# A change to a kernel

A Trainium2 kernel in raw Bass. Each change is traced through the code before it is run; then its result is given, and at the end why.

## The inputs

From the reference program:

~~~python
D_MODEL = 2048
BATCH = 1
SEQ = 256
DEPTH = 2
DEC_BATCH = 8
DEC_SEQ = 1
PAST_LEN = 2048
PAGE_SIZE = 128
N_EVEN = (DEPTH + 1) // 2
N_ODD = DEPTH // 2
N_HEADS = 16
HEAD_DIM = 96
KV_HEADS = 4
HPG = N_HEADS // KV_HEADS
ATT_W = N_HEADS * HEAD_DIM
KVW = 2 * KV_HEADS * HEAD_DIM
CMP_BLOCK = 32
SEL_BLOCK = 64
SEL_RATIO = SEL_BLOCK // CMP_BLOCK
TOP_K = 16
WINDOW = 512
SEL_QBLK = 32
WIN_QBLK = 128
ROPE_THETA = 10000.0
SCALE = HEAD_DIM ** -0.5
FORCE = 1e9
NEG = -1e30
CONV_CH = D_MODEL // 4
CONV_W = 31
POOL_CH = D_MODEL // 4
POOL_WINDOWS = (2, 4, 8, 16)
POOL_GROUPS = len(POOL_WINDOWS)
POOL_GC = POOL_CH // POOL_GROUPS
POOL_STATE = max(POOL_WINDOWS) - 1
SGU_CH = D_MODEL - POOL_CH
SGU_GROUPS = 4
SGU_GC = SGU_CH // SGU_GROUPS
CHUNK = 128
D_FF = 4 * D_MODEL
ALPHA = (2 * DEPTH) ** 0.25
BETA = (8 * DEPTH) ** -0.25
LN_EPS = 1e-5
EVEN_IN = ATT_W + 3 * KVW + 3 * N_HEADS + 2 * CONV_CH
EVEN_CAT = ATT_W + CONV_CH
ODD_IN = POOL_CH + 2 * SGU_CH
~~~

The reference program's inputs, by name, type and shape:

~~~text
x_prompt: float32 [1, 256, 2048]
x_sample: float32 [8, 1, 2048]
cache_cmp_kv: float32 [1, 160, 128, 2, 4, 96]
cache_sel_kv: float32 [1, 160, 128, 2, 4, 96]
cache_win_kv: float32 [1, 8, 512, 2, 4, 96]
state_conv: float32 [1, 8, 30, 512]
state_pool: float32 [1, 8, 15, 512]
page_table: int32 [8, 16]
w_in_even: float32 [1, 2048, 4912]
w_out_even: float32 [1, 2048, 2048]
cmp_pe_k: float32 [1, 32, 96]
cmp_pe_v: float32 [1, 32, 96]
cmp_w_k: float32 [1, 96, 96]
cmp_w_v: float32 [1, 96, 96]
conv_w: float32 [1, 31, 512]
conv_b: float32 [1, 512]
conv_ln_g: float32 [1, 512]
conv_ln_b: float32 [1, 512]
w_in_odd: float32 [1, 2048, 3584]
w_out_odd: float32 [1, 2048, 2048]
pool_w: float32 [1, 4, 128, 128]
pool_scale: float32 [1, 512]
sgu_ln_g: float32 [1, 1536]
sgu_ln_b: float32 [1, 1536]
sgu_w: float32 [1, 4, 128, 128]
sgu_b: float32 [1, 4, 128]
mlp_w1: float32 [2, 2048, 8192]
mlp_w2: float32 [2, 8192, 2048]
ln_mix_g: float32 [2, 2048]
ln_mix_b: float32 [2, 2048]
ln_ffn_g: float32 [2, 2048]
ln_ffn_b: float32 [2, 2048]
~~~

## The kernel

This version passes the check below. Parts that the changes do not touch are left out, as marked.

~~~python
import numpy as np
import concourse.bass as bass
from concourse import mybir
from concourse.alu_op_type import AluOpType as ALU
from contextlib import ExitStack
from collections import namedtuple
from itertools import islice
F32 = mybir.dt.float32
F32R = mybir.dt.float32r
I32 = mybir.dt.int32
ACT = mybir.ActivationFunctionType
AX = mybir.AxisListType
D = 2048
SEQ = 256
NB = 8
NT = SEQ + NB
KT = D // 128
HEADS, HD, KVH = 16, 96, 4
HPG = HEADS // KVH
ATT = HEADS * HD
KVW = 2 * KVH * HD
KW = KVH * HD
PAGES = 16
NCB = 64
CONV_W = 31
# ... lines 26 to 32 left out
G_EIN, G_EOUT, G_MLP0, G_OIN, G_OOUT, G_MLP1, G_END = 0, 10, 14, 46, 53, 57, 89
PIECE = 4 * 512
CONST = dict(ident=128, ones=128, gsum=128, blkz=64, cosp=96, sinp=96, coss=48, sins=48, causal=256,
             cmpadd=16, cmpmul=16, tril=128, poolr=64, rmask=8, pick=160, hsel=4, strip=4)
PARAM = dict(ln=8 * 16, cw=4 * CONV_W, cb=4, clg=4, clb=4, psc=4, wck=HD, wcv=HD)
# ... lines 38 to 44 left out
POFF, NPARAM = offsets(PARAM)
SEMS = """const_in x_in x_hi x_ready raw0 raw1 raw2 raw3 hi_ready lo_ready piece_done bank_done bank_free
pg0 pg1 pg2 pg3 ptab_in page_ready page_reduced pg_evac sum_mm sum_copied ck_mm ck_copied tok_pair tok_copied ts_ready ts_copied
gate_tr gate_copied conv_in rows_mm rows_copied rope_done kv_rot q_tr qz_done cmp_mm cmp_p cmp_gs pick_done imp_read lift_done pc_tr pc_copied
# ... lines 49 to 55 stand in the diff
win_out odd_in pin_done u_done gelu_v vtr vcopied vn_done wst_done mix_mm mix_ev pool_d pool_mm sgs_tr sgs_done
std_in std_out padded stored x_out dve_step act_step""".split()
Semaphores = namedtuple("Semaphores", SEMS)
def build(nc, io):
    with ExitStack() as ctx:
        base = nc.sbuf_base + (-nc.sbuf_base) % 32
        room = (nc.sbuf_usable_end - base) // 128 * 128 - 128
        ctx.enter_context(nc.sbuf_tensor("whole_buffer", [128, room // 4], F32))
        class Region:
            def __init__(self, start, end):
                self.next, self.end, self.at = start, end, {}
            def __call__(self, name, shape, dt=F32):
# ... lines 68 to 70 left out
                self.at[name] = self.next
                self.next += size + (-size) % 32
                assert self.next <= self.end, (name, "over by", self.next - self.end)
                return nc.alloc_sbuf_tensor_at(name, shape, dt, offset=base + self.at[name])
        new = Region(0, room)
        const = new("const", [128, NCONST])
        param = new("param", [128, NPARAM])
        x = new("x", [128, KT, NT])
        stage = new("stage", [128, 4, NT])
        mean = new("mean", [128, NT])
        rstd = new("rstd", [128, NT])
        wraw = new("wraw", [128, 4, PIECE])
        region_c = new.next
        whi = new("whi", [128, 2, PIECE], F32R)
        wlo = new("wlo", [128, 2, PIECE], F32R)
# ... lines 86 to 98 left out
        hg = a("hg", [128, 5, NT])
# ... lines 100 to 116 left out
        sumk = nc.alloc_sbuf_tensor_at("sumk", [HD, 4 * NCB], F32, offset=base + new.at["rstd"])
        unew = nc.alloc_sbuf_tensor_at("unew", [128, 4, NB], F32, offset=base + new.at["mean"])
        swin = nc.alloc_sbuf_tensor_at("swin", [128, 512], F32, offset=base + early.at["rtmp"])
        late = Region(a.at["page"] + 4 * KVW * 4, a.at["page"] + 8 * KVW * 4)
        uext = late("uext", [128, 4, SEQ + CONV_W - 1])
        usx = late("usx", [128, 4, NB, CONV_W])
        rows = late("rows", [128, 6, HD])
        rt = late("rt", [128, NB * CONV_W])
        orow = late("orow", [128, HD])
        small = Region(new.at["rstd"], new.at["rstd"] + 1024)
# ... lines 127 to 132 left out
        srow = b("srow", [128, 2112])
        pts = b("pts", [128, PAGES, 128])
        cprod = b("cprod", [128, 2, KVW])
        pc = b("pc", [128, 2, 16, 8])
        pct = b("pct", [128, 2, 128])
        sumr = b("sumr", [HD, KVH, 32])
        cvblk = b("cvblk", [128, KW])
        otmp = b("otmp", [128, KW])
        sump = b("sump", [HD, 32])
        ckp = b("ckp", [HD, 32])
        cmpa = nc.alloc_sbuf_tensor_at("cmpa", [128, 32, 32], F32, offset=base + b.at["srow"])
        cmpb = nc.alloc_sbuf_tensor_at("cmpb", [128, 32, 32], F32, offset=base + b.at["srow"] + 4096)
        tri = nc.alloc_sbuf_tensor_at("tri", [128, 32, 32], F32, offset=base + b.at["pts"])
        cvb = nc.alloc_sbuf_tensor_at("cvb", [NCB, 2, KW], F32, offset=base + b.at["pts"] + 4096)
        st_q = nc.alloc_sbuf_tensor_at("st_q", [128, 2, HPG, HD], F32, offset=base + b.at["cprod"])
# ... lines 148 to 153 stand in the diff
        pp0 = c2("pp0", [128, 512])
        ktp = c2("ktp", [HD, 2, 2, SEQ])
        ptp = c2("ptp", [128, 2, 512])
# ... lines 157 to 159 left out
        ocs = hg[0:HD, 4, 0:128]
        psums = nc.alloc_sbuf_tensor_at("psums", [128, KW], F32, offset=base + a.at["hg"] + NT * 4)
        stp = hg[:, 4, 136:264]
# ... lines 163 to 170 left out
        pext = o("pext", [128, 4, 15 + SEQ])
        psx = o("psx", [128, 4, NB, 16])
# ... lines 173 to 182 left out
        w1s = o("w1s", [128, SEQ + 15])
        w2s = o("w2s", [128, SEQ + 15])
        w3s = o("w3s", [128, NB])
        psa = ctx.enter_context(nc.psum_tensor("psa", [128, 4, 512], F32))
# ... lines 187 to 190 left out
        kin = [s.k0, s.k1, s.k2, s.k3]
        kin_p = [s.kq0, s.kq1, s.kq2, s.kq3]
        vin_p = [s.vq0, s.vq1, s.vq2, s.vq3, s.vq4]
        vin = [s.v0, s.v1, s.v2, s.v3, s.v4]
        def C(name, lo=0, hi=None, parts=128):
            return const[0:parts, OFF[name] + lo:OFF[name] + (CONST[name] if hi is None else hi)]
        def Pm(name, lo=0, hi=None, parts=128):
            return param[0:parts, POFF[name] + lo:POFF[name] + (PARAM[name] if hi is None else hi)]
        ident = C("ident")
# ... lines 200 to 207 left out
        def _(sp):
            def weights(G, p):
                if not (isinstance(G, int) and G == 0):
                    sp.wait_ge(s.lo_ready, 4 * G + p - 3)
                sp.dma_start(wraw[:, p, :], io.w[bass.ds(G, 1), p].rearrange("a q n -> q (a n)")).then_inc(raw[p], 16)
            def pages(j, r):
                ids = [sp.value_load(ptab[0:1, bass.ds(j * PAGES + 2 * r + q, 1)], min_val=0, max_val=io.cmp.shape[0] - 1)
                       for q in range(2)]
                if not (isinstance(j, int) and j == 0 and r < 4):
                    sp.wait_ge(s.page_reduced, j * 16 + 2 * r - 6)
                for q in range(2):
                    sp.dma_start(page[:, 2 * (r % 4) + q, :], io.cmp[bass.ds(ids[q], 1)].rearrange("a q n -> q (a n)"))\
                        .then_inc(pg[r % 4], 16)
            sp.dma_start(x[:].rearrange("p k t -> p (k t)"), io.x).then_inc(s.x_in, 16)
            for p in range(4):
                weights(0, p)
            sp.wait_ge(s.ptab_in, 16)
# ... lines 225 to 228 left out
            with sp.Fori(1, NB) as j:
# ... lines 230 to 235 left out
            def page_id(r, q):
                return sp.value_load(ptab[0:1, PAGES * r + q:PAGES * r + q + 1], min_val=0, max_val=io.cmp.shape[0] - 1)
            for u in range(40):
                if u < 4:
                    sp.wait_ge(s.lo_ready, 4 * (G_EOUT - 1) + u + 1)
# ... lines 241 to 247 stand in the diff
                    i = page_id(r, 4 * c + q)
                    sp.dma_start(kbuf[:, u % 4, q, :], io.selk[bass.ds(i, 1)].rearrange("a d n -> d (a n)")).then_inc(kin[u % 4], 16)
            for u in range(40):
                if u < 5:
                    sp.wait_ge(s.k_used, (37, 38, 39, 39, 40)[u])
# ... lines 253 to 265 stand in the diff
            with sp.Fori(G_EOUT + 1, G_END) as G:
                for p in range(4):
                    weights(G, p)
            for i in range(4):
                sp.wait_ge(s.ln_x, 3 * KT + 4 * i + 4)
                sp.dma_start(io.o_x[:, 4 * i * NT:(4 * i + 4) * NT], x[:, 4 * i:4 * i + 4, :].rearrange("p k t -> p (k t)"))\
                    .then_inc(s.x_out, 16)
            sp.wait_ge(s.x_out, 64)
        @block.gpsimd
        def _(pool):
            pool.dma_start(ptab[:], io.ptab).then_inc(s.ptab_in, 16)
            pool.dma_start(const[:], io.const).then_inc(s.const_in, 16)
            pool.dma_start(param[:], io.param).then_inc(s.const_in, 16)
# ... lines 279 to 286 stand in the diff
                pool.dma_start(bass.AP(io.o_kv_s.tensor, 128 * n, [[3 * KVW, NB], [512, m], [1, 128]]),
                               tsam[32 * n + 24:32 * n + 32, 3:3 + m, :]).then_inc(s.stored, 16)
            pool.wait_ge(s.rope_done, 1)
            pool.dma_start(io.o_rot[0], rows[:, 2, :]).then_inc(s.stored, 16)
            pool.dma_start(io.o_rot[1], rows[:, 3, :]).then_inc(s.stored, 16)
            pool.wait_ge(s.bank_done, 4 * G_EOUT)
            pool.dma_start(tri[:].rearrange("p a b -> p (a b)"), io.tri).then_inc(s.tri_in, 16)
            pool.wait_ge(s.kv_rot, 2)
            pool.wait_ge(s.tok_copied, 15)
# ... lines 296 to 301 stand in the diff
                pool.dma_start(kbuf[:, u % 4, 3, :], io.selk[bass.ds(i, 1)].rearrange("a d n -> d (a n)")).then_inc(kin_p[u % 4], 16)
            for u in range(8, 40):
# ... lines 304 to 322 stand in the diff
            pool.dma_start(lng[:], bass.AP(io.sgulg.tensor, 0, [[0, 128], [1, 1536]])).then_inc(s.odd_in, 16)
            pool.dma_start(lnb[:], bass.AP(io.sgulb.tensor, 0, [[0, 128], [1, 1536]])).then_inc(s.odd_in, 16)
# ... lines 325 to 336 stand in the diff
            mm = nc.tensor.matmul
            def group(G, hi, lo, xbase=None, hooks=None):
                nt = tiles(G)
                for p in range(4):
# ... lines 341 to 343 left out
                    for n in range(nt):
                        if p == 0 and not (isinstance(G, int) and G == 0):
                            pe.wait_ge(s.bank_free, 4 * G - 3 + n)
                        for kk in range(4):
# ... lines 348 to 351 left out
                            mm(out, wh, hi[:, k, :], start=(k == 0), stop=False)
                            mm(out, wh, lo[:, k, :], start=False, stop=False)
                            last = mm(out, wl, hi[:, k, :], start=False, stop=(k == KT - 1))
# ... lines 355 to 395 left out
            def compress_keys(j):
                pe.wait_ge(s.sum_copied, j)
                mm(psm[0:HD, 3, 0:256], Pm("wck", parts=HD), sumk[:], start=True, stop=True).then_inc(s.ck_mm, 1)
# ... lines 399 to 417 left out
            def gates():
# ... lines 419 to 422 left out
                mm(psm[0:32, 0, 96:144], hg[0:48, 4, NT - 32:NT], ident[0:48, 0:48], start=True, stop=True).then_inc(s.gate_tr, 1)
# ... lines 424 to 462 left out
            def query_hooks(p, n):
# ... lines 464 to 479 left out
                if p == 3:
                    pe.wait_ge(s.lift_done, 1)
                    pe.wait_ge(s.rows_copied, 1)
                    mm(psm[:, 1, 0:NCB], C("gsum"), plift[:], start=True, stop=True).then_inc(s.cmp_gs, 1)
                    nc.tensor.transpose(psm[0:NCB, 2, 0:128], pcmp[:], ident).then_inc(s.pc_tr, 1)
            group(9, xhi, xlo, None, query_hooks)
            def keys(u):
                c, r = divmod(u, 8)
                pe.wait_ge(kin[u % 4], k_landed(u))
# ... lines 489 to 492 left out
                if r == 0:
                    if c < 2:
                        pe.wait_ge(s.bank_free, 4 * (G_EOUT - 1) + c + 1)
                    else:
                        pe.wait_ge(s.k_evac, c - 1)
                for g in range(KVH):
                    last = mm(psa[32 * g:32 * g + 32, c % 2, :], qzr[:, r, 32 * g:32 * g + 32],
                              kbuf[:, u % 4, :, g * 128:(g + 1) * 128], start=(r == 0), stop=(r == NB - 1))
                last.then_inc(s.k_used, 1)
            def values(u):
                pe.wait_ge(vin[u % 5], v_landed(u))
                if u >= 8:
                    pe.wait_ge(vin_p[u % 5], 16 * (u // 5 - (0 if u % 5 > 2 else 1)))
# ... lines 506 to 513 left out
                    pe.wait_ge(s.o_half, phase - 1)
                if u >= 8 and r == 0:
                    pe.wait_ge(s.t_cp, sel_event + c + 1)
                bank = psm[:, 3, :] if phase % 2 == 0 else psa[:, 1, :]
                d = HD * (r % 4)
                for q in range(4):
                    for g in range(KVH):
                        p_t = ptw[:, q, 32 * g:32 * g + 32] if u < 8 else pts[:, 4 * c + q, 32 * g:32 * g + 32]
                        last = mm(bank[32 * g:32 * g + 32, d:d + HD], p_t, vbuf[:, u % 5, q, g * HD:(g + 1) * HD],
                                  start=(q == 0 and c == 0), stop=(q == 3 and (u < 8 or c == 3)), skip_group_check=True)
                last.then_inc(s.v_used, 1)
            key_units, value_units = iter(range(40)), iter(range(40))
            flips = {"n": 0}
            def flip_bank():
                if flips["n"] >= 2:
                    pe.wait_ge(s.t_cp, flips["n"] - 1)
# ... lines 530 to 533 left out
            def flip_queries(g, t, src):
                out = flip_bank()
                for h in range(HPG):
                    last = nc.tensor.transpose(out[0:HD, 128 * h:128 * h + 128], src[:, h * HD:(h + 1) * HD], ident)
                flipped(last)
            def plain_queries(g):
                for t in range(2):
                    flip_queries(g, t, tok[:, t, Q0 + g * KW:Q0 + (g + 1) * KW])
# ... lines 542 to 545 left out
            def prompt_keys(g):
                out = flip_bank()
                for kind, off in enumerate((KS0, KWN0)):
                    for t in range(2):
                        last = nc.tensor.transpose(out[0:HD, 256 * kind + 128 * t:256 * kind + 128 * t + 128],
                                                   tok[:, t, off + g * HD:off + (g + 1) * HD], ident)
                flipped(last)
            def block_scores(g):
                pe.wait_ge(s.t_cp, 2 * g + 2)
                if g == 0:
                    pe.wait_ge(s.pk_copied2, 1)
                    pe.wait_ge(s.bank_free, 4 * G_EOUT)
# ... lines 558 to 624 left out
            for g in range(KVH):
                for t in range(2):
                    if g or t:
                        pe.wait_ge(s.o_read, 2 * g + t)
                    mm(psm[:, 2, 0:KW], pct[32 * g:32 * g + 32, t, :], cvblk[32 * g:32 * g + 32, :], start=True, stop=True).then_inc(s.pv_mm, 1)
# ... lines 630 to 663 left out
            for i in range(26):
# ... lines 665 to 681 left out
                if i == 2:
# ... lines 683 to 685 left out
                    for n in range(4):
                        last = nc.tensor.transpose(out[:, 128 * n:128 * n + 128], swin[:, 128 * n:128 * n + 128], ident)
                    flipped(last)
                if i == 13:
                    sel_event = flips["n"]
                    for c in range(4):
# ... lines 692 to 699 stand in the diff
                    for n in range(4):
                        last = mm(psa[:, 0, 0:NT], ones, stage[:, n, :], start=(n == 0), stop=(n == 3))
                    last.then_inc(s.conv_mean, 1)
                if i == 15:
                    for n in range(4):
                        pe.wait_ge(s.conv_sq, n + 1)
                        last = mm(psa[:, 0, 0:NT], ones, hg[:, n, :], start=(n == 0), stop=(n == 3))
                    last.then_inc(s.conv_var, 1)
# ... lines 708 to 719 left out
            nc.tensor.transpose(psm[:, 0, 0:HD], ocs, ident[0:HD, 0:HD]).then_inc(s.ot_tr, 1)
# ... lines 721 to 724 left out
            for k in range(12):
                if k >= 2:
                    pe.wait_ge(s.cat_src, k - 1)
                bank = 1 + k % 2
# ... lines 729 to 735 left out
            def mean_hook(L):
                def hook(p, n):
                    if p == 0 and n == 3:
                        pe.wait_ge(s.ln_sum, L + 1)
                        mm(psm[:, 0, 0:NT], ones, s1[:], start=True, stop=True).then_inc(s.ln_mean, 1)
                return hook
            def norm(L):
# ... lines 743 to 748 left out
                mm(psm[:, 1, 0:NT], ones, sq[:, KT - 1, :], start=False, stop=True).then_inc(s.ln_tot, 1)
# ... lines 750 to 792 left out
            for g in range(4):
# ... lines 794 to 796 left out
                mm(psm[:, 3, 0:NT], pw[:, g, :], stage[:, g, :], start=True, stop=True).then_inc(s.pool_mm, 1)
# ... lines 798 to 816 left out
        def _(act):
            A = nc.scalar.activation
            def split(G, p):
# ... lines 820 to 827 left out
                A(whi[:, p % 2, :], wraw[:, p, :], ACT.Copy).then_inc(s.hi_ready, 1)
# ... lines 829 to 841 left out
            def page_out(j):
# ... lines 843 to 845 left out
                A(psums[:], psm[:, 2, 0:KW], ACT.Copy).then_inc(s.pg_evac, 1)
# ... lines 847 to 862 left out
            def ts_copy(j):
                act.wait_ge(s.ts_ready, j)
                A(tsam[:, bass.ds(j - 1, 1), :], psm[:, 1, 0:128].rearrange("p (a n) -> p a n", a=1), ACT.Copy).then_inc(s.ts_copied, 1)
# ... lines 866 to 884 left out
            A(hg[0:48, 4, :], psa[0:48, 2, 0:NT], ACT.Sigmoid).then_inc(s.bank_free, 1)
            def glu_a(n, bank, G):
                act.wait_ge(s.bank_done, 4 * G + bank + 1)
                A(uext[:, n, CONV_W - 1:], psa[:, bank, 0:SEQ], ACT.Copy).then_inc(s.act_step, 1)
# ... lines 889 to 908 left out
            A(hg[:, 0, :], psa[:, 3, 0:NT], ACT.Sigmoid).then_inc(s.bank_free, 1)
# ... lines 910 to 912 left out
            for n in range(3):
                act.wait_ge(s.bank_done, 37 + n + (n == 2))
                A(hg[:, 1 + n, :], psa[:, n, 0:NT], ACT.Sigmoid).then_inc(s.bank_free, 1 if n < 2 else 2)
# ... lines 916 to 943 left out
            for r in range(NB):
                act.wait_ge(s.cv_mm, r + 1)
                A(cvb[:, r % 2, :], psm[0:NCB, 3, 0:KW], ACT.Copy).then_inc(s.cv_copied, 1)
# ... lines 947 to 959 left out
            for i in range(25):
# ... lines 961 to 999 left out
                if i == 14:
                    for n in range(4):
                        act.wait_ge(s.conv_y, n + 1)
                        A(hg[:, n, :], stage[:, n, :], ACT.Square).then_inc(s.conv_sq, 1)
                if i == 16:
                    root(1, rstd[:])
                if i == 17:
                    for n in range(4):
                        act.wait_ge(s.conv_y, 4 + n + 1)
                        A(hg[:, n, :], stage[:, n, :], ACT.Sigmoid).then_inc(s.conv_sig, 1)
# ... lines 1010 to 1013 left out
            act.wait_ge(s.conv_z, 1)
            for i in range(4):
                A(xhi[:, 12 + i, :], stage[:, i, :], ACT.Copy).then_inc(s.cat_hi, 1)
            for i in range(12):
                cat_high(i, i)
                if i == 3:
                    act.wait_ge(s.pv_mm, 32)
                    split(G_EOUT, 0)
            split(G_EOUT, 1)
            def residual(i):
                A(yacc[:, bass.ds(4 * i, 4), :], x[:, bass.ds(4 * i, 4), :], ACT.Copy, scale=ALPHA).then_inc(s.y_init, 1)
            def first_groups(G0, n):
                later(G0)
                act.wait_ge(s.stored, 16 * n)
                for i in range(4):
                    residual(i)
                split(G0 + 1, 0)
                split(G0 + 1, 1)
                with act.Fori(G0 + 1, G0 + 3) as G:
# ... lines 1033 to 1039 stand in the diff
                for i in range(3):
                    act.wait_ge(s.ln_cent, 4 * L + i + 1)
                    A(sq[:, 4 * i:4 * i + 4, :], yacc[:, 4 * i:4 * i + 4, :], ACT.Square).then_inc(s.ln_sq, 1)
                if L < 3:
# ... lines 1044 to 1058 left out
            def hidden(G0, f, hb, start=False):
                with act.Fori(0, 4) as g:
# ... lines 1061 to 1066 left out
                    for n in range(5):
# ... lines 1068 to 1074 left out
                        if n >= 1:
                            act.wait_ge(s.sq_done, hb - 1 + 4 * m + n)
                            A(hhi[:, bass.ds(4 * g + n - 1, 1), :], stage[:, n - 1:n, :], ACT.Copy).then_inc(s.hh_done, 1)
# ... lines 1078 to 1092 left out
                    split(G + 1, 1)
                norm(L)
            norm(0)
# ... lines 1096 to 1102 stand in the diff
                A(pext[:, n, 15:], psa[:, n, 0:SEQ], ACT.Copy).then_inc(s.pin_done, 1)
                A(psx[:, n, :, 15:16], psa[:, n, SEQ:NT].rearrange("p (b a) -> p b a", a=1), ACT.Copy).then_inc(s.bank_free, 1)
            split(G_OIN + 1, 1)
            with act.Fori(0, 3) as g:
# ... lines 1107 to 1109 left out
                for n in range(4):
                    act.wait_ge(s.bank_done, 4 * G + n + 1)
                    A(ub[:, bass.ds(4 * g + n, 1), :], psa[:, n:n + 1, 0:NT], ACT.Gelu_apprx_tanh).then_inc(s.bank_free, 1)
# ... lines 1113 to 1122 left out
                split(G + 1, 1)
            root(4, bst[:, 0:8, 7])
            root(5, bst[0:NB, 8:12, 7])
# ... lines 1126 to 1132 stand in the diff
        def _(dve):
            V = nc.vector
            steps = {"n": 0, "roots": 0}
# ... lines 1136 to 1140 left out
            def step(ins):
                steps["n"] += 1
                ins.then_inc(s.dve_step, 1)
                dve.wait_ge(s.dve_step, steps["n"])
            def split(G, p):
                dve.wait_ge(s.hi_ready, 4 * G + p + 1)
                V.tensor_tensor(wlo[:, p % 2, :], wraw[:, p, :], whi[:, p % 2, :].bitcast(F32), ALU.subtract).then_inc(s.lo_ready, 1)
# ... lines 1148 to 1153 left out
            def page_scale(j, r):
                dve.wait_ge(pg[r % 4], j * 64 + 32 * (r // 4 + 1))
                for q in range(2):
                    v = page[:, (2 * r + q) % 8, :].rearrange("p (a g d) -> p a g d", a=2, g=KVH)
                    V.tensor_tensor(v, v, bc(pe_rep[:].rearrange("p a (g d) -> p a g d", g=1), 128, 2, KVH, HD), ALU.mult)\
                        .then_inc(s.page_ready, 1)
            def tok_copy(j, half):
                dve.wait_ge(s.tok_pair, 2 * j - 1 + half)
                dst = tok[:, :, bass.ds((j - 1) * 512 + 256 * half, 256)].rearrange("p t (n c) -> p n t c", n=2)
                V.tensor_copy(dst, psm[:, 0, :].rearrange("p (n t c) -> p n t c", n=2, t=2)).then_inc(s.tok_copied, 1)
            def ck_copy(j):
                dve.wait_ge(s.ck_mm, j)
                V.tensor_copy(ckt[:, bass.ds(j - 1, 1), :], psm[0:HD, 3, 0:256].rearrange("p (a n) -> p a n", a=1)).then_inc(s.ck_copied, 1)
# ... lines 1167 to 1238 left out
            def spread(q, n):
                zflat = q[:].rearrange("p a b -> p (a b)")
                dst = bass.AP(zflat.tensor, zflat.offset, [list(zflat.ap[0]), [32, KVH], [132, NB], [1, 4]])
                V.tensor_copy(dst, psm[0:HD, 0, 128 * n:128 * n + 128].rearrange("p (g a b) -> p g a b", g=KVH, b=4)).then_inc(s.qz_done, 1)
# ... lines 1243 to 1258 left out
            dve.wait_ge(s.bank_done, 4 * G_EOUT)
# ... lines 1260 to 1276 left out
            def query_rope(g):
                if g:
                    dve.wait_ge(s.t_mm, turned_event[g - 1])
                q = tok[:, :, Q0 + g * KW:Q0 + (g + 1) * KW].rearrange("p t (h d) -> p t h d", d=HD)
# ... lines 1281 to 1292 left out
            step(V.reduce_sum(st[:, 1:2], rt[:, 0:HD], AX.X))
            step(V.tensor_scalar(srow[:, 2048:2049], st[:, 1:2], SCALE, None, ALU.mult))
            step(V.tensor_tensor(rt[:, 0:HD], rows[:, 1, :], rows[:, 3, :], ALU.mult))
# ... lines 1296 to 1306 stand in the diff
                                     ALU.mult))
                step(V.reduce_sum(stage[:, n, SEQ:NT], rt[:].rearrange("p (b w) -> p b w", w=CONV_W), AX.X))
                step(V.tensor_scalar(stage[:, n, SEQ:NT], stage[:, n, SEQ:NT], Pm("cb", n, n + 1), None, ALU.add))
            tap_order = iter([(w, n) for w in range(CONV_W) for n in range(4)])
            def taps(m):
                for w, n in islice(tap_order, m):
                    tap = Pm("cw", n * CONV_W + w, n * CONV_W + w + 1)
                    if w == 0:
                        ins = V.tensor_scalar(stage[:, n, 0:SEQ], uext[:, n, 0:SEQ], tap, Pm("cb", n, n + 1), ALU.mult, ALU.add)
                    else:
                        ins = V.scalar_tensor_tensor(stage[:, n, 0:SEQ], uext[:, n, w:w + SEQ], tap, stage[:, n, 0:SEQ],
                                                     ALU.mult, ALU.add)
                    if w == CONV_W - 1 and n == 3:
                        ins.then_inc(s.conv_sum, 1)
                    elif n == 3:
                        step(ins)
            def bank_out(c):
# ... lines 1324 to 1333 left out
                V.scalar_tensor_tensor(srow[:, 512 * n:512 * n + 512].rearrange("p (a b) -> p a b", b=64),
# ... lines 1335 to 1420 left out
            def own_rows(ph):
                dve.wait_ge(s.dve_step, steps["n"])
                dve.wait_ge(s.v_used, (4, 8, 24, 40)[ph])
                src = psm[:, 3, 0:KW] if ph % 2 == 0 else psa[:, 1, 0:KW]
# ... lines 1425 to 1440 left out
            for i in range(26):
# ... lines 1442 to 1464 left out
                if i == 14:
                    dve.wait_ge(s.conv_mean, 1)
                    step(V.tensor_scalar(mean[:], psa[:, 0, 0:NT], 1.0 / 512, None, ALU.mult))
                    for n in range(4):
                        V.tensor_tensor(stage[:, n, :], stage[:, n, :], mean[:], ALU.subtract).then_inc(s.conv_y, 1)
                    own_rows(1)
                if i == 16:
                    dve.wait_ge(s.conv_var, 1)
                    inverse_root(V.tensor_scalar(rstd[:], psa[:, 0, 0:NT], 1.0 / 512, EPS, ALU.mult, ALU.add), rstd[:])
                    for n in range(4):
                        step(V.tensor_tensor(stage[:, n, :], stage[:, n, :], rstd[:], ALU.mult))
                        V.tensor_scalar(stage[:, n, :], stage[:, n, :], Pm("clg", n, n + 1), Pm("clb", n, n + 1), ALU.mult, ALU.add)\
                            .then_inc(s.conv_y, 1)
                if i == 18:
                    for n in range(4):
                        dve.wait_ge(s.conv_sig, n + 1)
                        ins = V.tensor_tensor(stage[:, n, :], stage[:, n, :], hg[:, n, :], ALU.mult)
                    ins.then_inc(s.conv_z, 1)
# ... lines 1483 to 1588 left out
            def hidden(G0, f, hb):
                with dve.Fori(0, 4) as g:
# ... lines 1591 to 1594 left out
                    for n in range(5):
# ... lines 1596 to 1600 left out
                        if n >= 1:
                            dve.wait_ge(s.hh_done, hb - 1 + 4 * m + n)
                            V.tensor_tensor(hlo[:, bass.ds(4 * g + n - 1, 1), :], stage[:, n - 1:n, :],
                                            hhi[:, bass.ds(4 * g + n - 1, 1), :].bitcast(F32), ALU.subtract).then_inc(s.hid_ready, 1)
# ... lines 1605 to 1616 left out
            last_groups(G_EOUT, 0, 1)
# ... lines 1618 to 1629 left out
            for n in range(2):
                v_copy(n, 0)
                split(G_OIN + 5 + n, 2)
                v_copy(n, 1)
                split(G_OIN + 5 + n, 3)
                split(G_OIN + 6 + n, 0)
# ... lines 1636 to 1642 stand in the diff
                w = 2 << g
                src, n = pext[:, g, :], 1
                for lev in range(g + 1):
                    dst = (w1s, w2s)[lev % 2]
                    lo = 2 * n - 1
                    step(V.tensor_tensor(dst[:, lo:W], src[:, lo:W], src[:, lo - n:W - n], ALU.add))
                    src, n = dst, 2 * n
                step(V.tensor_tensor(stage[:, g, 0:16], src[:, 15:31], C("poolr", 16 * g, 16 * g + 16), ALU.mult))
                V.tensor_tensor(stage[:, g, 0:16], stage[:, g, 0:16], pext[:, g, 15:31], ALU.subtract)
                V.scalar_tensor_tensor(stage[:, g, 16:SEQ], src[:, 31:W], 1.0 / w, pext[:, g, 31:W], ALU.mult, ALU.subtract)
                step(V.reduce_sum(w3s[:], psx[:, g, :, 16 - w:16], AX.X))
                V.scalar_tensor_tensor(stage[:, g, SEQ:NT], w3s[:], 1.0 / w, psx[:, g, :, 15], ALU.mult, ALU.subtract)\
                    .then_inc(s.pool_d, 1)
            for i in range(12):
                n = 128 if i < 8 else NB
                src = vtok[:, i // 4, 384 * (i % 4):384 * (i % 4) + 384] if i < 8 else vsam[:, 384 * (i - 8):384 * (i - 8) + 384]
                ins = V.bn_stats(bst[0:n, i, 0:6], src)
# ... lines 1660 to 1664 left out
            for n, lo, hi in ((128, 0, 8), (NB, 8, 12)):
                inverse_root(V.tensor_scalar(bst[0:n, lo:hi, 7], bst[0:n, lo:hi, 7], EPS, None, ALU.add), bst[0:n, lo:hi, 7])
# ... lines 1667 to 1703 left out
def host_constants():
# ... lines 1705 to 1741 left out
    return c, np.ascontiguousarray(tri)
def kernel(**inputs):
    import concourse.bacc as bacc
    from concourse.bass_utils import run_bass_kernel_spmd as run
    v = {k: np.asarray(a) for k, a in inputs.items()}
    def cols(w):
        n = w.shape[1] // 512
        return w.reshape(4, 4, 128, n, 512).transpose(3, 0, 2, 1, 4).reshape(n, 4, 128, PIECE)
    def feat(a):
        return a.reshape(-1, 128).T
    we = v["w_in_even"][0]
    cut = ATT + _KV
    we = np.concatenate([we[:, :cut + 48], np.zeros((D, 80), np.float32), we[:, cut + 48:], np.zeros((D, 128), np.float32)], 1)
# ... lines 1755 to 1762 left out
    tokens = np.concatenate([v["x_prompt"][0], v["x_sample"][:, 0]], 0)
    par = np.zeros((128, NPARAM), np.float32)
    def put(name, a, rows=128):
        par[0:rows, POFF[name]:POFF[name] + PARAM[name]] = a
    put("ln", np.concatenate([feat(v[n][l]) for l in range(2) for n in ("ln_mix_g", "ln_mix_b", "ln_ffn_g", "ln_ffn_b")], 1))
    put("cw", v["conv_w"][0].T.reshape(4, 128, CONV_W).transpose(1, 0, 2).reshape(128, -1))
    put("cb", feat(v["conv_b"][0]))
    put("clg", feat(v["conv_ln_g"][0]))
    put("clb", feat(v["conv_ln_b"][0]))
# ... lines 1772 to 1777 stand in the diff
    ins = dict(
        w=np.concatenate(groups, 0),
        x=tokens.T.reshape(KT, 128, NT).transpose(1, 0, 2).reshape(128, KT * NT),
        const=const, tri=tri, param=par,
        pe=np.tile(np.concatenate([v["cmp_pe_k"][0], v["cmp_pe_v"][0]], 1), (4, 1)),
# ... lines 1783 to 1793 stand in the diff
        sgub=v["sgu_b"][0].reshape(512), sgulg=v["sgu_ln_g"][0], sgulb=v["sgu_ln_b"][0],
# ... lines 1795 to 1801 stand in the diff
                            for k, a in ins.items()},
                **{k: nc.dram_tensor(k, shape, F32, kind="ExternalOutput").ap() for k, shape in outs.items()})
    io = namedtuple("Arrays", list(dram))(**dram)
    build(nc, io)
    r = run(nc, [{"in_" + k: a for k, a in ins.items()}], core_ids=[0]).results[0]
    y = r["o_x"].reshape(128, KT, NT).transpose(2, 1, 0).reshape(NT, D)
    kv = r["o_kv_p"].reshape(SEQ, 3, 2, KVH, HD)
    kvs = r["o_kv_s"].reshape(NB, 3, 2, KVH, HD)
    rot = r["o_rot"].reshape(2, KVH, NB, HPG, HD)[:, :, :, 0].transpose(0, 2, 1, 3)
    sel_s = np.stack([rot[0], kvs[:, 1, 1]], 1)[:, None]
    win_s = np.concatenate([r["o_win"].reshape(NB, 511, 2, KVH, HD), np.stack([rot[1], kvs[:, 2, 1]], 1)[:, None]], 1)
    def chans(a):
        return np.moveaxis(a, (1, 0), (-2, -1)).reshape(a.shape[2:] + (512,))
    return (y[None, :SEQ], y[SEQ:, None],
# ... lines 1816 to 1821 stand in the diff
~~~

## The check

Each version is built for the chip and then run in the instruction-level simulator with its race detector on. The run must end, and the outputs must be finite and agree with the reference within bounds. A version can fail by a data race, a semaphore race, a deadlock, NaN or inf, wrong values, a read of memory that it has not written, or a refusal by the build. The simulator fills memory that was never written with NaN and refuses most reads of bytes that still belong to an earlier tile.

## Change 1, to the kernel above

~~~diff
--- before.py
+++ after.py
@@ -49,7 +49,7 @@
 cv_mm cv_copied ocmp_mm ocmp_copied tri_in k0 k1 k2 k3 k_used k_evac win_ready win_exp sel_ready sel_exp
 kq0 kq1 kq2 kq3 vq0 vq1 vq2 vq3 vq4 v0 v1 v2 v3 v4 v_used o_half ot_tr o_row
 ln_sum ln_mean ln_cent ln_sq ln_var ln_tot ln_part ln_norm ln_x ln_xhi y_init
-conv_sum conv_mean conv_sq conv_var conv_sig conv_y conv_z
+glu_done conv_sum conv_mean conv_sq conv_var conv_sig conv_y conv_z
 pk_prod pk_mm pk_copied pk_mm2 pk_copied2 cv_blk sc_mm sc_read gexp gcexp gp_done q_rot
 t_mm t_cp s_mm s_read s_max p_exp pv_mm o_read
 cat_src cat_hi cat_tr relu_done sq_done hh_done hid_ready
@@ -148,6 +148,7 @@
         qtmp = nc.alloc_sbuf_tensor_at("qtmp", [128, 2, 384], F32, offset=base + b.at["cprod"] + 3072)
         kbuf = nc.alloc_sbuf_tensor_at("kbuf", [HD, 4, 4, KVH * 128], F32, offset=base + new.at["wraw"])
         vbuf = nc.alloc_sbuf_tensor_at("vbuf", [128, 5, 4, KW], F32, offset=base + new.at["wraw"])
+        vrow = nc.alloc_sbuf_tensor_at("vrow", [128, 5, 2, 2 * KW], F32, offset=base + new.at["wraw"])
         c2 = Region(region_c, region_b)
         qpt = c2("qpt", [HD, 2, 8, 128])
         otok0 = c2("otok0", [128, ATT])
@@ -241,7 +242,7 @@
                 else:
                     sp.wait_ge(s.k_used, u - 3)
                 if u < 8:
-                    sp.dma_start(kbuf[:, u % 4], io.wink[u].rearrange("q d n -> d q n")).then_inc(kin[u % 4], 16)
+                    sp.dma_start(kbuf[:, u % 4].rearrange("d q n -> d (q n)"), io.wink[u]).then_inc(kin[u % 4], 16)
                     continue
                 r, c = u % 8, u // 8 - 1
                 for q in range(3):
@@ -253,13 +254,14 @@
                 else:
                     sp.wait_ge(s.v_used, u - 4)
                 if u < 8:
-                    src = io.win[u].rearrange("(q p) n -> p q n", p=128)[:, :, KW:KVW]
-                    sp.dma_start(vbuf[:, u % 5], src).then_inc(vin[u % 5], 16)
+                    sp.dma_start(vbuf[:, u % 5].rearrange("p q n -> p (q n)"), io.winv[u]).then_inc(vin[u % 5], 16)
                     continue
                 r, c = (u - 8) // 4, u % 4
                 for q in range(3):
                     i = page_id(r, 4 * c + q)
-                    sp.dma_start(vbuf[:, u % 5, q, :], io.selv[bass.ds(i, 1)].rearrange("a q n -> q (a n)")).then_inc(vin[u % 5], 16)
+                    at = 64 * (q % 2)
+                    sp.dma_start(vrow[at:at + 64, u % 5, q // 2, :], io.selv[bass.ds(i, 1)].rearrange("a q n -> q (a n)"))\
+                        .then_inc(vin[u % 5], 16)
             for p in range(4):
                 sp.wait_ge(s.v_used, 37 + p)
                 weights(10, p)
@@ -279,8 +281,7 @@
             pool.dma_start(pe_rep[:].rearrange("p a d -> p (a d)"), io.pe).then_inc(s.const_in, 16)
             pool.wait_ge(s.page_reduced, NB * PAGES)
             nc.gpsimd.memset(uext[:, :, 0:CONV_W - 1], 0.0).then_inc(s.padded, 1)
-            for c in range(4):
-                pool.dma_start(usx[:, c, :, 0:CONV_W - 1], io.stconv[:, c]).then_inc(s.conv_in, 16)
+            pool.dma_start(usx[:].rearrange("p c b w -> p (c b w)"), io.stconv).then_inc(s.conv_in, 16)
             pool.wait_ge(s.ts_copied, 8)
             for n in range(4):
                 m = 5 if n < 2 else 4
@@ -296,6 +297,10 @@
             for t in range(2):
                 pool.dma_start(io.o_kv_p[t], tok[:, t, ATT:]).then_inc(s.stored, 16)
             for u in range(8, 40):
+                if u == 20:
+                    pool.wait_ge(s.glu_done, 8)
+                    pool.dma_start(io.o_conv_p, uext[:, :, SEQ:SEQ + CONV_W - 1]).then_inc(s.stored, 16)
+                    pool.dma_start(io.o_conv_s, usx[:].rearrange("p c b w -> p (c b w)")).then_inc(s.stored, 16)
                 pool.wait_ge(s.k_used, u - 3)
                 at = PAGES * (u % 8) + 4 * (u // 8 - 1) + 3
                 i = pool.value_load(ptab[0:1, at:at + 1], min_val=0, max_val=io.cmp.shape[0] - 1)
@@ -304,19 +309,14 @@
                 pool.wait_ge(s.v_used, u - 4)
                 at = PAGES * ((u - 8) // 4) + 4 * (u % 4) + 3
                 i = pool.value_load(ptab[0:1, at:at + 1], min_val=0, max_val=io.cmp.shape[0] - 1)
-                pool.dma_start(vbuf[:, u % 5, 3, :], io.selv[bass.ds(i, 1)].rearrange("a q n -> q (a n)")).then_inc(vin_p[u % 5], 16)
-            pool.wait_ge(s.conv_z, 1)
-            pool.dma_start(io.o_conv_p, uext[:, :, SEQ:SEQ + CONV_W - 1]).then_inc(s.stored, 16)
-            for c in range(4):
-                pool.dma_start(io.o_conv_s[:, c], usx[:, c, :, 1:CONV_W]).then_inc(s.stored, 16)
+                pool.dma_start(vrow[64:128, u % 5, 1, :], io.selv[bass.ds(i, 1)].rearrange("a q n -> q (a n)")).then_inc(vin_p[u % 5], 16)
             pool.wait_ge(s.x_ready, 32)
             for r in range(NB):
                 pool.wait_ge(s.bank_done, 4 * (G_MLP0 + 1 + 3 * r))
                 pool.dma_start(io.o_win[r], io.win[r, 1:512]).then_inc(s.win_out, 16)
             pool.wait_ge(s.x_ready, 64)
             nc.gpsimd.memset(pext[:, :, 0:15], 0.0).then_inc(s.padded, 1)
-            for c in range(4):
-                pool.dma_start(psx[:, c, :, 0:15], io.stpool[:, c]).then_inc(s.odd_in, 16)
+            pool.dma_start(psx[:].rearrange("p c b w -> p (c b w)"), io.stpool).then_inc(s.odd_in, 16)
             pool.dma_start(wst[:].rearrange("p g i -> p (g i)"), io.sguw).then_inc(s.odd_in, 16)
             pool.dma_start(sgub[:].rearrange("p g i -> p (g i)"), bass.AP(io.sgub.tensor, 0, [[0, 128], [1, 512]])).then_inc(s.odd_in, 16)
             pool.dma_start(pw[:].rearrange("p g i -> p (g i)"), io.poolw).then_inc(s.odd_in, 16)
@@ -325,12 +325,11 @@
             pool.dma_start(ws0[:], io.sguw0).then_inc(s.odd_in, 16)
             pool.wait_ge(s.bank_free, 4 * (G_OIN + 1))
             pool.dma_start(io.o_pool_p, pext[:, :, SEQ:SEQ + 15]).then_inc(s.stored, 16)
-            for c in range(4):
-                pool.dma_start(io.o_pool_s[:, c], psx[:, c, :, 1:16]).then_inc(s.stored, 16)
+            pool.dma_start(io.o_pool_s, psx[:].rearrange("p c b w -> p (c b w)")).then_inc(s.stored, 16)
             pool.wait_ge(s.vn_done, 1)
             pool.dma_start(io.o_vn_p, vtok[:, 1, :]).then_inc(s.stored, 16)
             pool.dma_start(io.o_vn_s, vsam[:]).then_inc(s.stored, 16)
-            pool.wait_ge(s.stored, 16 * 20)
+            pool.wait_ge(s.stored, 16 * 14)
             pool.wait_ge(s.win_out, 16 * NB)
         @block.tensor
         def _(pe):
@@ -692,8 +691,9 @@
                         pe.wait_ge(s.sel_exp, c + 1)
                         out = flip_bank()
                         for n in range(4):
-                            last = nc.tensor.transpose(out[:, 128 * n:128 * n + 128],
-                                                       srow[:, 512 * c + 128 * n:512 * c + 128 * n + 128], ident)
+                            halves = bass.AP(srow[:].tensor, srow[:].offset + 512 * c + 256 * (n // 2) + 64 * (n % 2),
+                                             [list(srow[:].ap[0]), [128, 2], [1, 64]])
+                            last = nc.tensor.transpose(out[:, 128 * n:128 * n + 128], halves, ident)
                         flipped(last)
                     pe.wait_ge(s.conv_sum, 1)
                     pe.wait_ge(s.k_evac, 5)
@@ -1033,7 +1033,7 @@
                     later(G)
                     split(G + 1, 0)
                     split(G + 1, 1)
-            first_groups(G_EOUT, 13)
+            first_groups(G_EOUT, 10)
             def norm(L):
                 G = (G_MLP0, G_OIN, G_MLP1, G_END)[L] - 1
                 later(G)
@@ -1096,7 +1096,7 @@
             mlp(G_MLP0, 1, 1)
             later(G_OIN)
             split(G_OIN + 1, 0)
-            act.wait_ge(s.odd_in, 16 * 10)
+            act.wait_ge(s.odd_in, 16 * 7)
             act.wait_ge(s.padded, 2)
             for n in range(4):
                 act.wait_ge(s.bank_done, 4 * G_OIN + n + 1)
@@ -1126,7 +1126,7 @@
             for i in range(16):
                 act.wait_ge(s.cat_src, 12 + i + 1)
                 A(xhi[:, i, :], stage[:, i % 4, :], ACT.Copy).then_inc(s.cat_hi, 1)
-            first_groups(G_OOUT, 20)
+            first_groups(G_OOUT, 14)
             norm(2)
             mlp(G_MLP1, 3, 65)
         @block.vector
@@ -1296,11 +1296,12 @@
             step(V.reduce_sum(st[:, 2:3], rt[:, 0:HD], AX.X))
             step(V.tensor_scalar(st[:, 2:3], st[:, 2:3], SCALE, None, ALU.mult))
             dve.wait_ge(s.bank_free, 4 * G_EOUT)
-            dve.wait_ge(s.conv_in, 16 * 4)
+            dve.wait_ge(s.conv_in, 16)
             dve.wait_ge(s.padded, 1)
             for n in range(4):
-                V.tensor_tensor(uext[:, n, CONV_W - 1:], uext[:, n, CONV_W - 1:], hg[:, n, 0:SEQ], ALU.mult)
-                step(V.tensor_tensor(usx[:, n, :, CONV_W - 1], unew[:, n, :], hg[:, n, SEQ:NT], ALU.mult))
+                V.tensor_tensor(uext[:, n, CONV_W - 1:], uext[:, n, CONV_W - 1:], hg[:, n, 0:SEQ], ALU.mult).then_inc(s.glu_done, 1)
+                V.tensor_tensor(usx[:, n, :, CONV_W - 1], unew[:, n, :], hg[:, n, SEQ:NT], ALU.mult).then_inc(s.glu_done, 1)
+            dve.wait_ge(s.glu_done, 8)
             for n in range(4):
                 step(V.tensor_tensor(rt[:].rearrange("p (b w) -> p b w", w=CONV_W), usx[:, n, :, :],
                                      bc(Pm("cw", n * CONV_W, (n + 1) * CONV_W).rearrange("p (a w) -> p a w", a=1), 128, NB, CONV_W),
@@ -1636,7 +1637,7 @@
                 split(G_OIN + 6 + n, 1)
             v_copy(2, 0)
             v_copy(2, 1)
-            dve.wait_ge(s.odd_in, 16 * 10)
+            dve.wait_ge(s.odd_in, 16 * 7)
             dve.wait_ge(s.vcopied, 9)
             W = SEQ + 15
             for g in range(4):
@@ -1772,6 +1773,9 @@
     put("psc", feat(v["pool_scale"][0]))
     put("wck", v["cmp_w_k"][0], HD)
     put("wcv", v["cmp_w_v"][0], HD)
+    def spare(a, n):
+        a = np.concatenate([a, np.zeros((NB, n, 512), np.float32)], 1)
+        return a.reshape(NB, -1, 4, 128).transpose(3, 2, 0, 1)
     n_pool = v["cache_cmp_kv"].shape[1]
     sel = v["cache_sel_kv"][0]
     win = v["cache_win_kv"][0]
@@ -1783,11 +1787,12 @@
         ptab=v["page_table"].reshape(1, NB * PAGES),
         cmp=v["cache_cmp_kv"][0].reshape(n_pool, 128, KVW),
         selk=sel[:, :, 0].transpose(0, 3, 2, 1).reshape(n_pool, HD, KVH * 128),
-        selv=sel[:, :, 1].reshape(n_pool, 128, KW),
-        wink=win[:, :, 0].reshape(NB, 4, 128, KVH, HD).transpose(0, 1, 4, 3, 2).reshape(NB, 4, HD, KVH * 128),
+        selv=sel[:, :, 1].reshape(n_pool, 2, 64, KW).transpose(0, 2, 1, 3).reshape(n_pool, 64, 2 * KW),
+        wink=win[:, :, 0].reshape(NB, 4, 128, KVH, HD).transpose(0, 4, 1, 3, 2).reshape(NB, HD, 4 * KVH * 128),
+        winv=win[:, :, 1].reshape(NB, 4, 128, KW).transpose(0, 2, 1, 3).reshape(NB, 128, 4 * KW),
         win=win.reshape(NB, 512, KVW),
-        stconv=v["state_conv"][0].reshape(NB, 30, 4, 128).transpose(3, 2, 0, 1),
-        stpool=v["state_pool"][0].reshape(NB, 15, 4, 128).transpose(3, 2, 0, 1),
+        stconv=spare(v["state_conv"][0], 1).reshape(128, 4 * NB * 31),
+        stpool=spare(v["state_pool"][0], 1).reshape(128, 4 * NB * 16),
         poolw=v["pool_w"][0].transpose(1, 0, 2).reshape(128, 512),
         sguw=v["sgu_w"][0].transpose(2, 0, 1).reshape(128, 512),
         sguw0=np.broadcast_to(v["sgu_w"][0][:, 0, 0], (128, 4)),
@@ -1795,7 +1800,7 @@
     )
     ins = {k: np.ascontiguousarray(a) for k, a in ins.items()}
     outs = dict(o_x=(128, KT * NT), o_kv_p=(2, 128, _KV), o_kv_s=(NB, _KV), o_rot=(2, 128, HD), o_win=(NB, 511, KVW),
-                o_conv_p=(128, 4, 30), o_conv_s=(128, 4, NB, 30), o_pool_p=(128, 4, 15), o_pool_s=(128, 4, NB, 15),
+                o_conv_p=(128, 4, 30), o_conv_s=(128, 4 * NB * 31), o_pool_p=(128, 4, 15), o_pool_s=(128, 4 * NB * 16),
                 o_vn_p=(128, 1536), o_vn_s=(NB, 1536))
     nc = bacc.Bacc("TRN2", target_bir_lowering=False, num_devices=1)
     dram = dict(**{k: nc.dram_tensor("in_" + k, a.shape, mybir.dt.from_np(a.dtype), kind="ExternalInput").ap()
@@ -1816,6 +1821,6 @@
             kv[None, None, :, 0], kvs[None, :, None, 0],
             kv[None, None, :, 1], sel_s[None],
             kv[None, None, :, 2], win_s[None],
-            chans(r["o_conv_p"])[None, None], chans(r["o_conv_s"])[None],
-            chans(r["o_pool_p"])[None, None], chans(r["o_pool_s"])[None],
+            chans(r["o_conv_p"])[None, None], chans(r["o_conv_s"].reshape(128, 4, NB, 31)[..., 1:])[None],
+            chans(r["o_pool_p"])[None, None], chans(r["o_pool_s"].reshape(128, 4, NB, 16)[..., 1:])[None],
             r["o_vn_p"][None, None], r["o_vn_s"][None, :, None])
~~~

### Trace

1. Hunks in order.
   - SEMS: adds `glu_done`.
   - `vrow` [128,5,2,768] placed over `wraw`, where `vbuf` also lies.
   - SP: window keys into `kbuf[:, u % 4]` as one flat row from `io.wink[u]`. Window values from the new `io.winv`. Selected values into `vrow` as 64-partition pieces.
   - Pool: one `stconv` load; conv stores moved to u == 20 of the key loop behind `glu_done` 8; the fourth value page into `vrow[64:128, ..., 1, :]`; one `stpool` load; one `o_pool_s` store; `stored` 20 to 14.
   - PE: the probability transposes read `srow` through a two-run AP.
   - ACT: `first_groups` counts 13 to 10 and 20 to 14; `odd_in` 10 to 7.
   - DVE: `conv_in` 64 to 16; GLU products count on `glu_done` instead of `step`; `odd_in` 10 to 7.
   - Host: `spare`, new `selv`, `wink`, `winv`, `stconv`, `stpool`, output shapes, slices.

2. Does `vrow` fit and coincide with `vbuf`? `vbuf` is 5·4·384·4 = 30720 bytes per partition; `vrow` is 5·2·768·4 = 30720; `wraw` is 4·2048·4 = 32768. One slot is 6144 bytes in both. `vrow[:, s, h, :]` covers `vbuf[:, s, 2h:2h+2, :]`. The names match bytewise.

3. Which token lies where? Host `selv` is `reshape(n_pool, 2, 64, KW).transpose(0, 2, 1, 3)`: row p holds token p, then token 64+p. Page q lands at partition `64 * (q % 2)`, half `q // 2`. So `vbuf` piece n has, on partitions 0..63, page 2(n//2), token 64(n%2)+p, and on 64..127, page 2(n//2)+1, same token. Examples: n=0 gives page 0 tokens 0..63 and page 1 tokens 0..63; n=1 gives tokens 64..127 of both; n=3 gives tokens 64..127 of pages 2 and 3. Pool's q=3 gives partition 64, half 1, as `vrow[64:128, u % 5, 1, :]` says.

4. Do the probabilities match? The AP starts at 512c + 256(n//2) + 64(n%2) with `[128, 2], [1, 64]`. For n=1, c=0 the columns are 64..127 and 192..255: page 0 and page 1, tokens 64..127. For n=3, c=3: 1536+256+64 = 1856..1919 and 1984..2047; the last column is 2047, inside the 2048 scores, and the own score at 2048 is untouched. `srow` is in page-token order because `keys` multiplies `kbuf[:, u % 4, :, g * 128:(g + 1) * 128]`, that is q-major columns. The result partition p pairs with step 3's row p. `values` uses `pts[:, 4 * c + q, ...]` with `vbuf[:, u % 5, q, ...]`, so the contraction agrees. Both operands still cover all 128 partitions.

5. Is that operand legal? Partition stays in dim 0 and the later dims step inside the row, as the Trainium skill's SBUF page demands. Its free size is 128, matching the 128 output partitions. `mm` already takes a multi-dimensional moving operand, `kbuf[:, u % 4, :, ...]`; a split operand inside `transpose` is not among the printed calls. Whether the builder compares dimension lists there is not shown, so a small risk stays.

6. Window path. `winv` is reshape (8,4,128,384), transpose(0,2,1,3), flat: row p is q-major, token 128q+p, as the old `(q p) n -> p q n` gave. The transposes of `swin` at i == 2 are unchanged and take 128 contiguous columns each, so window order stays. `wink` with transpose(0,4,1,3,2) is [b, d, q, g, token], equal to the old DMA's result. Each is one DMA as before, so the landed counts are the same. Selected units still have three SP DMAs on `vin` and one on `vin_p`.

7. Slot reuse for values. SP u<5 waits `k_used` 37,38,39,39,40. Slot 1, bytes 6144..12287, touches key slots 0 and 1, last read by units 36 and 37, so 38 is right. Pool's first unit 8 uses slot 3 and waits `v_used` 4, which covers unit 3, that slot's earlier reader. SP and pool write disjoint parts: pages 0 and 2 on partitions 0..63, page 1 in half 0, page 3 in half 1 of 64..127. No overlap.

8. State loads. `spare(v["state_conv"][0], 1)` makes (8,31,512), then (8,31,4,128), then (128,4,8,31), flat 992; `usx` is 4·8·31 = 992. `psx` is 4·8·16 = 512 and `spare` gives 16. Column 30 of `usx` is now also written by the DMA. Could it land after the GLU product? DVE waits `conv_in` 16, the full count of the only load, before the product. Column 15 of `psx`: ACT waits `odd_in` 16·7 before its copy. The loads on `odd_in` are psx, wst, sgub, pw, lng, lnb, ws0 = 7. The old count was 4+6 = 10, so the old constant agrees.

9. GLU sequence. Each of four trips increments `glu_done` twice: 8. The products touch disjoint columns per n and `uext` and `usx` are different buffers, so no product reads another's result. `dve.wait_ge(s.glu_done, 8)` stands before the first read of `usx`, and `taps` run later. The Vector page says that a read right after a write on the same engine can be stale without a semaphore; this wait supplies it. `steps["n"]` no longer counts the four products, but the helper counts and increments together, so its waits remain exact. Could a wait of 8 be met otherwise? All eight increments are DVE's and 8 is the total.

10. Does the moved pool block close a cycle? Pool at u=20 needs DVE past GLU, which waits `bank_free` 4·G_EOUT, `conv_in` and `padded`; the last two come from earlier pool instructions. Pool has already issued fourth pages for units 8..19. PE at u=16 (c=2) waits `k_evac` 1. `bank_out`, whose body is left out in part, is defined after the GLU code and so is called after it. DVE must therefore pass GLU before PE reaches unit 20, and PE's earlier units need nothing held by the new wait. The ACT gates at `bank_free` follow group 9, not pool unit 20. No cycle is found.

11. Are the moved stores ordered? `uext[:, :, 256:286]` and the whole of `usx` are final after `glu_done` 8; DVE's own `conv_in` wait also orders the state load before the store. Later printed accesses to both are reads. `rt`, `rows` and `orow` have separate space in `late`. Reuse by later stages waits in `first_groups` on `stored`: ts 4, rot 2, kv_p 2, conv 2 = 10. The old 4+2+2+5 = 13 agrees. After that o_pool_p, o_pool_s, vn_p, vn_s give 14; the old 13+5+2 = 20 agrees. Waits at totals cannot be met early by partial increments.

12. Pool state store: it waits `bank_free` 4·(G_OIN+1), incremented by the `psx` copies; the `odd_in` wait lies before those on ACT. All 16 columns are written. The host takes `[..., 1:]` of 31 and 16 columns, giving 30 and 15: the old `1:CONV_W` and `1:16`.

13. One semaphore more: the printed lists hold 147 names, under the 256 on the core, of which some are reserved. The left-out lines hide nothing whose arithmetic the diff changes in a visible way.

14. Weighing. The riskiest new access is the split `srow` transpose against the 64-row pages; steps 3 and 4 match it token by token, with `[128, 2], [1, 64]` closing it. The early conv stores are closed by `pool.wait_ge(s.glu_done, 8)`. The residue is a possible builder objection to a three-dimensional transpose input. A pass is forecast.

Verdict before the run: it passes the check (chance of passing: 85 in 100).

### Result

The version was refused by the build.

~~~text
AssertionError: matmul: the stationary operand (lhsT) lowers to [[2112, 128], [128, 2], [1, 64]], which must be a [K, M] pattern with exactly one free dimension (got 3 dims including the partition dim); slice or rearrange lhsT so its free dims merge (the compiler back end: "RHS AP can only have one free dimension")
  line 1810, in kernel: build(nc, io)
  line 334, in build: @block.tensor
  line 696, in _: last = nc.tensor.transpose(out[:, 128 * n:128 * n + 128], halves, ident)
~~~

## Trying a fix

The message refuses the stationary operand of the `transpose` at line 696. `halves` lowers to [[2112, 128], [128, 2], [1, 64]]: 128 partitions at the row pitch of `srow`, then two free dimensions, where the stationary side may have one. The step of 128 exceeds the run of 64, so the two cannot merge. Change 1 set this off by replacing a contiguous 128-column slice with tokens of two pages. Step 5 left this builder rule open. A repair must supply stationary operands whose free dims merge into one and, with the new value layout kept, still place page 2(n//2) on partitions 0 to 63 and the next page on 64 to 127. Two products per piece, each on 64 contiguous columns, do that at the fault; reordering `srow` would disturb its 64-token blocks. No other printed stationary operand has two free runs.

~~~diff
--- before.py
+++ after.py
@@ -692,7 +692,8 @@
                         out = flip_bank()
                         for n in range(4):
-                            halves = bass.AP(srow[:].tensor, srow[:].offset + 512 * c + 256 * (n // 2) + 64 * (n % 2),
-                                             [list(srow[:].ap[0]), [128, 2], [1, 64]])
-                            last = nc.tensor.transpose(out[:, 128 * n:128 * n + 128], halves, ident)
+                            for q in range(2):
+                                col = 512 * c + 256 * (n // 2) + 128 * q + 64 * (n % 2)
+                                last = mm(out[64 * q:64 * q + 64, 128 * n:128 * n + 128], srow[:, col:col + 64], ident,
+                                          start=True, stop=True)
                         flipped(last)
                     pe.wait_ge(s.conv_sum, 1)
~~~

Each product now has one 64-column run as stationary operand and `ident` as moving one, so the refusal should go. The halves fill all 128 output partitions in the page order of `vrow`, and `flipped(last)` still increments once, after the last product. New risks are an output of 64 partitions starting at 64 and non-finite scores spreading through the identity product. A fault of change 1 that the refusal hid could also show. These seem smaller than the evidence for a pass. Chance of passing: 84 in 100.

The patched version read memory that it had not written, or went out of bounds.

~~~text
RuntimeError: Attempt to read data for sbuf tensor vbuf_114 (id: 72) accessed memory that's potentially conflicting with
  - vrow_115 (line 151, 
~~~

### A second try, on top of the first

The first fault is gone: the build accepts the split products. Another fault of change 1, which the refusal hid, now shows. The message, cut after its mention of line 151, says that a read of `vbuf_114` touches memory potentially conflicting with `vrow_115`. Change 1 allocates `vrow` at the offset of `wraw`, exactly over `vbuf`. For units 8 and up, SP and Pool write selected values through `vrow`, while `values` reads them through `vbuf[:, u % 5, q, ...]`. The bytes coincide, but they belong to the tensor written last, so the read is refused. A repair must write and read under one name. `vrow[p, s, h, :]` is `vbuf[p, s, 2h:2h+2, :]` flattened, so both writers can name `vbuf`, which window loads and reads already use, and `vrow` can go.

~~~diff
--- before.py
+++ after.py
@@ -149,5 +149,4 @@
         kbuf = nc.alloc_sbuf_tensor_at("kbuf", [HD, 4, 4, KVH * 128], F32, offset=base + new.at["wraw"])
         vbuf = nc.alloc_sbuf_tensor_at("vbuf", [128, 5, 4, KW], F32, offset=base + new.at["wraw"])
-        vrow = nc.alloc_sbuf_tensor_at("vrow", [128, 5, 2, 2 * KW], F32, offset=base + new.at["wraw"])
         c2 = Region(region_c, region_b)
         qpt = c2("qpt", [HD, 2, 8, 128])
@@ -261,5 +260,7 @@
                     i = page_id(r, 4 * c + q)
                     at = 64 * (q % 2)
-                    sp.dma_start(vrow[at:at + 64, u % 5, q // 2, :], io.selv[bass.ds(i, 1)].rearrange("a q n -> q (a n)"))\
+                    h = 2 * (q // 2)
+                    sp.dma_start(vbuf[at:at + 64, u % 5, h:h + 2, :].rearrange("p a n -> p (a n)"),
+                                 io.selv[bass.ds(i, 1)].rearrange("a q n -> q (a n)"))\
                         .then_inc(vin[u % 5], 16)
             for p in range(4):
@@ -310,5 +311,6 @@
                 at = PAGES * ((u - 8) // 4) + 4 * (u % 4) + 3
                 i = pool.value_load(ptab[0:1, at:at + 1], min_val=0, max_val=io.cmp.shape[0] - 1)
-                pool.dma_start(vrow[64:128, u % 5, 1, :], io.selv[bass.ds(i, 1)].rearrange("a q n -> q (a n)")).then_inc(vin_p[u % 5], 16)
+                pool.dma_start(vbuf[64:128, u % 5, 2:4, :].rearrange("p a n -> p (a n)"),
+                               io.selv[bass.ds(i, 1)].rearrange("a q n -> q (a n)")).then_inc(vin_p[u % 5], 16)
             pool.wait_ge(s.x_ready, 32)
             for r in range(NB):
~~~

The same bytes are written by the same number of DMAs, with the same counts and waits, but under the name that `values` reads, so the ownership refusal should close. Two pieces of 384 columns are adjacent and merge into the 768-column row of `io.selv`. No space is added. What remains is a fault that this stop hid: a race of the early conv stores, or wrong values from the 64-partition products. The trace closed the first and the column order closes the second. Chance of passing: 87 in 100.

The patched version passed the check.

The run confirms that the operand rule and the ownership rule are both met, and that the values agree; the patched version was not run on a chip. The first patch cures the refusal; the second leaves bytes, DMAs and waits as they were and changes only the name that the check sees. The price is two products where one transpose stood, 32 for 16. That `flipped(last)` increments once rests on a left-out body.

## Why change 1 failed

The data argument of `transpose` is the stationary operand, and a stationary operand may have one free dimension. Two free dimensions merge only if the outer step equals the inner extent, which would have to be 64 here. The rule comes from the message. Before the change each transpose took 128 adjacent columns of `srow`, one run.

The simulator has a second rule: bytes belong to the tensor through which they were written, and most reads through another name, such as this matmul's read of `vbuf`, are refused even where the two layouts coincide. Before the change the selected values were written and read through `vbuf` alone.

On a chip. The build refuses this version, so no program exists and nothing reaches a chip.

The trace in hindsight. Step 5 went wrong. It reached the exact operand and noted that "a split operand inside `transpose` is not among the printed calls", then leaned on "`mm` already takes a multi-dimensional moving operand, `kbuf[:, u % 4, :, ...]`". That precedent is for the other role. The Trainium skill's tensor engine page gives `out = in.T @ identity` and `lhsT.T @ rhs`, so the transposed data sits in the stationary place, and printed stationary operands such as `qzr[:, r, 32 * g:32 * g + 32]`, `ones` and `pct[32 * g:32 * g + 32, t, :]` each have one free dimension. The dim 0 rule and the free size of 128 say nothing of how many free dimensions a role allows. Step 14 named the risk and still forecast a pass.

Step 2 established that `vrow` and `vbuf` match bytewise, which is true, but no step asked whether the simulator accepts a write through one name and a read through the other.

The token pairing of steps 3 and 4 recounts correctly, and the patched version keeps it.

To carry over. When a change splits the data operand of a TensorE `transpose`, treat it as the stationary operand and check that its free dimensions merge into one step and count. A moving operand with more dimensions is no precedent. When a change adds a second name over the same bytes, check also that each read goes through the name that wrote them.
